# A change to a kernel

A Trainium2 kernel in Tile. Each change is traced through the code before it is run; then its result is given, and at the end why.

## The inputs

From the reference program:

~~~python
D_MODEL = 2048
BATCH = 1
SEQ = 512
DEPTH = 1
HEAD_DIM = 128
A_Q_HEADS = 8
A_KV_HEADS = 2
A_GROUP = A_Q_HEADS // A_KV_HEADS
WINDOW = 128
A_BLOCK = 128
B_HEADS = 8
GRID_W = 64
WIN_H = 8
WIN_W = 16
Q_COL_BLOCK = 16
K_COL_SPAN = Q_COL_BLOCK + WIN_W
D_FF = 5632
CONV_W = 3
ROPE_THETA = 10000.0
EPS = 1e-6
NEG = -1e30
A_Q_DIM = A_Q_HEADS * HEAD_DIM
A_KV_DIM = A_KV_HEADS * HEAD_DIM
B_DIM = B_HEADS * HEAD_DIM
IN_SPLITS = [A_Q_DIM, A_KV_DIM, A_KV_DIM, B_DIM, B_DIM, B_DIM, D_MODEL, D_MODEL]
IN_COLS = sum(IN_SPLITS)
kernel_name = "hybrid_window_gqa_natten_convglu"
_drawn_inputs = setup_inputs
def setup_inputs(seed: int = 0) -> dict:
    key = jax.random.key(seed)
    ks = jax.random.split(key, 20)
    f32 = jnp.float32
    def nrm(k, shape, scale):
        return jax.random.normal(k, shape, f32) * scale
    L = DEPTH
    return {
        "x": jax.random.normal(ks[0], (BATCH, SEQ, D_MODEL), f32),
        "norm_mix": 1.0 + nrm(ks[1], (L, D_MODEL), 0.02),
        "w_in": nrm(ks[2], (L, D_MODEL, IN_COLS), D_MODEL ** -0.5),
        "a_q_norm": 1.0 + nrm(ks[3], (L, HEAD_DIM), 0.02),
        "a_k_norm": 1.0 + nrm(ks[4], (L, HEAD_DIM), 0.02),
        "a_sink": nrm(ks[5], (L, A_Q_HEADS), 0.5),
        "b_q_norm": 1.0 + nrm(ks[6], (L, HEAD_DIM), 0.02),
        "b_k_norm": 1.0 + nrm(ks[7], (L, HEAD_DIM), 0.02),
        "b_rpb": nrm(ks[8], (L, B_HEADS, 2 * WIN_H - 1, 2 * WIN_W - 1), 0.1),
        "w_branch_a": nrm(ks[9], (L, A_Q_DIM, D_MODEL), A_Q_DIM ** -0.5),
        "w_branch_b": nrm(ks[10], (L, B_DIM, D_MODEL), B_DIM ** -0.5),
        "w_out": nrm(ks[11], (L, D_MODEL, D_MODEL), D_MODEL ** -0.5),
        "norm_ffn": 1.0 + nrm(ks[12], (L, D_MODEL), 0.02),
        "w_up": nrm(ks[13], (L, D_MODEL, 2 * D_FF), D_MODEL ** -0.5),
        "conv_w": nrm(ks[14], (L, CONV_W, 2 * D_FF), CONV_W ** -0.5),
        "conv_b": nrm(ks[15], (L, 2 * D_FF), 0.01),
        "w_down": nrm(ks[16], (L, D_FF, D_MODEL), D_FF ** -0.5),
    }
def setup_inputs(seed=0):
    import zlib
    import numpy as np
    out = dict(_drawn_inputs(seed))
    spreads = {}
    factors = {'norm_mix': 8.0,
     'a_q_norm': 8.0,
     'a_k_norm': 8.0,
     'a_sink': 8.0,
     'b_q_norm': 8.0,
     'b_k_norm': 8.0,
     'b_rpb': 6.726,
     'norm_ffn': 3.904,
     'conv_b': 7.769}
    for name, (base, spread) in spreads.items():
        noise = np.random.default_rng([zlib.crc32(name.encode()), seed]).standard_normal(out[name].shape)
        drawn = base * np.exp(spread * noise) if base else spread * noise
        out[name] = __import__('jax').numpy.asarray(drawn.astype(out[name].dtype))
    for name, factor in factors.items():
        out[name] = (out[name] * factor).astype(out[name].dtype)
    return out
~~~

## The kernel

This version passes the check below. Parts that the changes do not touch are left out, as marked.

~~~python
import math
from collections import deque
from contextlib import ExitStack
from functools import partial
import concourse.bass as bass
import concourse.tile as tile
from concourse import mybir
from concourse.masks import make_identity
from concourse._compat import with_exitstack
F32 = mybir.dt.float32
F32R = mybir.dt.float32r
AF = mybir.ActivationFunctionType
ALU = mybir.AluOpType
AX = mybir.AxisListType
PSUM = bass.MemoryType.PSUM
P = 128
D = 2048
S = 512
NT = S // P
KD = D // P
D_FF = 5632
HD = 128
EPS = 1e-6
ISQ = 1.0 / math.sqrt(HD)
KEPT = (("gffn", 16), ("conv_w", 264), ("conv_b", 88))
SMALLS = (("gqb", 1), ("gkb", 1), ("sink", 8), ("gqa", 128), ("gka", 128),
          ("cos", 256), ("sin", 256), ("mask_a", 384))
N_SLOTS, N_EXTRA, N_P, N_TR, N_QR, AHEAD = 56, 8, 8, 4, 7, 400
FILL, EDGE = 124, 120
FIRST_HEAD, BETWEEN_HEADS, AHEAD_OF_ROWS = 24, 9.5, 4
READY = (2, 4, 6, 9, 12, 15, 16, 16)
LOADS = 1, 2, 3, 5, 6, 7, 8, 9
SPLITS = 3, 4, 5, 7, 8, 9, 10, 11
AHEAD_OF_SPLITS = 5, 6, 7, 9, 10, 11, 12
C_QA, C_KVA, C_QB, C_KB, C_VB, C_GA, C_GB = 0, 1024, 1536, 2560, 3584, 4608, 6656
# ... lines 36 to 42 left out
):
    nc = tc.nc
    pool = lambda name, bufs, **kw: ctx.enter_context(tc.tile_pool(name=name, bufs=bufs, **kw))
# ... lines 46 to 48 left out
    big = pool("big", 1)
    pool("edge", 1, side="right").tile([P, EDGE], F32, tag="edge", name="edge")
    opened = {name: ExitStack() for name in ("inner", "loads", "rest")}
    def open_(stack, name, **kw):
        return opened[stack].enter_context(
            tc.tile_pool(name=name, bufs=1, reuse_waits="tile", **kw))
# ... lines 55 to 57 left out
    ffn["ahead"], ffn["limit"] = 1, -1
    extra = open_("loads", "extra", side="right")
    att = {}
    first_banks = pool("pmm", 4, space=PSUM)
    more_banks = open_("inner", "pmm1", space=PSUM)
    banks = {"mm": deque([first_banks] * 4 + [more_banks] * 4)}
    def slot(dt=F32):
        return big.tile([P, S], dt, tag="s", name="s", bufs=N_SLOTS)
    def sums_slot(j):
        if j >= N_EXTRA // 4:
            return slot(F32R)
        return extra.tile([P, S], F32R, tag="e", name="e", bufs=N_EXTRA)
    def scratch():
        return tmp["p"].tile([P, S], F32, tag="t", name="t", bufs=tmp["n"])
    def bank(tag):
        banks[tag].rotate(-1)
        bufs = 4 if tag == "mm" else N_TR
        return banks[tag][-1].tile([P, S], F32, tag=tag, name=tag, bufs=bufs)
    def dma(dst, src):
        tc.keep_in_program_order(nc.sync.dma_start(dst, src))
    def mm(o, l, r, start, stop):
        return nc.tensor.matmul(
            o, l, r, start=start, stop=stop, skip_group_check=True).ins
    gmix = const.tile([P, KD], F32, tag="gmix", name="gmix")
    dma(gmix, norm_mix)
    warm = const.tile([P, 1], F32, tag="warm", name="warm")
    nc.vector.memset(warm, 0.0)
    nc.scalar.activation(warm, warm, AF.Square)
    ident = const.tile([P, P], F32, tag="ident", name="ident")
    make_identity(nc, ident)
    mhalf = const.tile([P, 16], F32, tag="mhalf", name="mhalf")
    nc.gpsimd.memset(mhalf, -0.5)
    ones = const.tile([P, P], F32, tag="ones", name="ones")
    nc.gpsimd.memset(ones, 1.0)
    nsink = const.tile([P, 8], F32, tag="nsink", name="nsink")
    n_kept = sum(width for _, width in KEPT)
    smalls = const.tile([P, n_kept], F32, tag="smalls", name="smalls")
    fill.tile([P, FILL], F32, tag="fill", name="fill")
    part = {}
    def parts_of(held, names):
        at = 0
        for name, width in names:
            part[name] = held[:, at:at + width]
            at += width
    parts_of(smalls, KEPT)
    gffn, cb = part["gffn"], part["conv_b"]
    cw = part["conv_w"].rearrange("p (f w) -> p f w", w=3)
    def load_masks():
        masks = att["rows"].tile([P, 1184], F32, tag="masks", name="masks")
        dma(masks[:, :small_in.shape[1] - n_kept], small_in[:, n_kept:])
        parts_of(masks, SMALLS)
        for name in ("cos", "sin"):
            part[name] = part[name].rearrange("p (t f) -> p t f", t=NT)
        nc.vector.tensor_scalar(nsink, part["sink"], -1.0, None, op0=ALU.mult)
    steps, units, queue = [], [], deque()
    at = {"load": 0, "sums": 0, "prep": 0, "use": 0}
    keep = tc.keep_in_program_order
    def step(layout, w, cols, acts, evac, k0=0, nk=KD, before=None, pre=None, post=None):
        steps.append(partial(run_step, layout, nk, acts, evac, before, pre, post))
        for k in range(k0, k0 + nk, 2):
            rows = w[k * P:(k + 2) * P]
            units.append(Tiles(
                [rows[:, c:c + n].rearrange("(b p) n -> p b n", p=P) for c, n in cols], len(units)))
    def ready(phase, d):
        while at[phase] < len(units) and at[phase] <= min(at["use"] + d, ffn["limit"]):
            at[phase] += 1
            yield units[at[phase] - 1]
    def load_units(d):
        for u in ready("load", d):
            u.load()
    def prep_to(n, hooks=((), (), ()), **kw):
        for i in range(at["prep"], min(n, ffn["limit"]) + 1):
            load_units(i - at["use"])
            units[i].prep(*hooks, **kw)
            hooks = (), (), ()
            at["prep"] += 1
        run_all(*hooks)
    def run_all(*hooks):
        for works in hooks:
            for work in works:
                work()
    carried = []
    def advance(*between):
        hooks = [[*carried], [], []]
        carried.clear()
        for u in ready("sums", 2):
# ... lines 144 to 146 left out
            for place, op in zip((1, 2), ops):
                hooks[place].append(op)
            carried.extend(ops[2:])
        for place, op in enumerate(between):
            hooks[place].append(op)
        prep_to(at["use"] + 1, hooks)
        load_units(ffn["ahead"])
        make_early()
    def next_unit():
        u = units[at["use"]]
        at["use"] += 1
        return u
    def run_queued(n):
        with tc.high_priority(offset=AHEAD):
            for _ in range(min(n, len(queue))):
                queue.popleft()()
    timeline, clock = [], {"slot": 0}
    def plan(slot, work, *args):
        timeline.append((slot, len(timeline), partial(work, *args)))
    def run_planned(until):
        timeline.sort()
        with tc.high_priority(offset=AHEAD):
            while timeline and timeline[0][0] <= until:
                timeline.pop(0)[2]()
    def behind_unit():
        return tc.issue_after(last["pe"])
    def run_step(layout, nk, acts, evac, before, pre, post):
        if pre:
            pre()
        kpb, outs = 2, 4
        ps = [bank("mm") for _ in range(outs)]
        for kb in range(nk // kpb):
            if before:
                before(kb)
            u = next_unit()
            hi, lo = u.hi, u.lo
            advance()
            for o in range(outs):
                if timeline:
                    run_planned(clock["slot"])
                    clock["slot"] += 1
                for a in range(kpb):
                    k = kb * kpb + a
                    ah, al = acts[k]
                    c = slice(o * P, (o + 1) * P)
# ... lines 192 to 196 left out
                    mm(ps[o], lh, rl, False, False)
                    last["pe"] = mm(ps[o], ll, rh, False, k == nk - 1)
        for o in range(outs):
            evac(o, ps[o])
        if post:
            post()
    last = {}
    def split(src, alloc=slot, g=None):
        hi, lo = alloc(F32R), alloc(F32R)
        if g is None:
            nc.scalar.copy(hi, src)
            nc.vector.tensor_tensor(lo, src, hi.bitcast(F32), ALU.subtract)
        else:
            last["act"] = nc.scalar.activation(hi, src, AF.Copy, scale=g).ins
            last["dve"] = nc.vector.scalar_tensor_tensor(
                lo, src, g, hi.bitcast(F32), op0=ALU.mult, op1=ALU.subtract).ins
        return hi, lo
    def rs_from(ss, n, count, by, eps):
        nc.vector.tensor_scalar(ss, ss, by / count, eps, op0=ALU.mult, op1=ALU.add)
        nc.gpsimd.tensor_tensor(ss, ss, mhalf[:, :n], ALU.pow)
    def square_sum(name, k, src):
        if k == 0:
            sq = sums[name] = (
                slot() if name == "m" else tmp["p"].tile([P, S], F32, tag="sq", name="sq", bufs=1))
            nc.scalar.activation(sq, src, AF.Square)
        else:
            one = scratch()
            nc.scalar.activation(one, src, AF.Square)
            nc.vector.tensor_tensor(sums[name], sums[name], one, ALU.add)
    def row_factor(name):
        sq, b = sums[name], bank("tr" if "tr" in banks else "mm")
        for t in range(NT):
            with tc.issue_after(last["pe"]):
                nc.tensor.matmul(b[:, t:t + 1], sq[:, t * P:(t + 1) * P], ones[:, :1],
                                 start=True, stop=True)
        rs = const.tile([P, NT], F32, tag="rs" + name, name="rs")
        nc.vector.tensor_scalar(rs, b[:, :NT], 1.0 / D, EPS, op0=ALU.mult, op1=ALU.add)
        if name == "m":
            for by in (1, HD):
                rows["eps", by] = const.tile([P, NT], F32, tag=f"eps{by}", name="eps")
                nc.vector.tensor_scalar(rows["eps", by], rs, by * EPS, None, op0=ALU.mult)
        nc.gpsimd.tensor_tensor(rs, rs, mhalf[:, :NT], ALU.pow)
        def spread():
            for t in range(NT):
                dg = scratch()[:, :P]
                nc.vector.tensor_scalar(dg, ident, rs[:, t:t + 1], None, op0=ALU.mult)
                with tc.issue_after(last["pe"]):
                    nc.tensor.matmul(
                        b[:, t * P:(t + 1) * P], ones, dg, start=True, stop=True)
            row = const.tile([P, S], F32, tag="row", name="row")
            nc.scalar.copy(row, b)
            return rs, row
        return spread
    hT, h2T, rows, sums = [], [], {}, {}
    xt, squared, stage_ends = [], [], []
    def load_xT(n):
        for k in range(len(xt), len(xt) + n):
            if k == KD - 2:
                held["x"] = quad("u")
            xt.append(slot() if k < KD - 2 else held["x"][:, k % 2])
            dma(xt[k], x_t[k * P:(k + 1) * P])
    def first_loads():
        ffn["limit"] = stage_ends[0]
        load_xT(1)
        hT.append(split(xt[0], g=gmix[:, :1]))
        units[0].load(pieces=2)
        at["load"] = 1
        prep_to(0, pieces=2)
        load_xT(1)
        prep_to(1)
        load_xT(4)
    def split_hT(kb):
        done = len(hT)
        for k in range(done, READY[kb]):
            hT.append(split(xt[k], g=gmix[:, k:k + 1]))
        load_xT(min(READY[min(kb + 3, 7)] , KD) - len(xt))
        if kb == 5:
            dma(smalls, small_in[:, :n_kept])
            ffn["ahead"] = 4
        with tc.issue_after(last["act"]), tc.issue_after(last["dve"]):
            for k in range(len(squared), done):
                squared.append(square_sum("m", k, xt[k]))
        if kb == 7:
            rows["rs"], rows["m"] = row_factor("m")()
    def load_row(src):
        raw = att["rows"].tile([P, 4, HD], F32, tag="qr", name="qr", bufs=N_QR)
        dma(raw.rearrange("p h d -> p (h d)"), src)
        return raw
    def head_square(raw, nh, t, sums, by, eps):
        sq = scratch().rearrange("p (h d) -> p h d", d=HD)
        rs = sums[:, t, :nh]
        for h in range(nh):
            nc.scalar.activation(sq[:, h], raw[:, h], AF.Square, accum_out=rs[:, h:h + 1])
        rs_from(rs, nh, HD, by, eps)
    def head_norm(raw, nh, t, sums):
        nc.vector.tensor_tensor(
            raw[:, :nh], raw[:, :nh],
            sums[:, t, :nh].unsqueeze(2).to_broadcast([P, nh, HD]), ALU.mult)
    def rotary(raw, nh, g, t):
        nc.vector.tensor_tensor(
            raw[:, :nh], raw[:, :nh], g.unsqueeze(1).to_broadcast([P, nh, HD]), ALU.mult)
        r4 = raw.rearrange("p h (two f) -> p h two f", two=2)[:, :nh]
        a = scratch().rearrange("p (h two f) -> p h two f", two=2, f=HD // 2)[:, :nh]
        b = scratch().rearrange("p (h two f) -> p h two f", two=2, f=HD // 2)[:, :nh]
        cs = part["cos"][:, t].unsqueeze(1).unsqueeze(1).to_broadcast([P, nh, 2, HD // 2])
        sn = part["sin"][:, t].unsqueeze(1).unsqueeze(1).to_broadcast([P, nh, 2, HD // 2])
        nc.vector.tensor_tensor(a, r4, cs, ALU.mult)
        nc.vector.tensor_tensor(b, r4, sn, ALU.mult)
        nc.vector.tensor_tensor(r4[:, :, 0], a[:, :, 0], b[:, :, 1], ALU.subtract)
        nc.vector.tensor_tensor(r4[:, :, 1], a[:, :, 1], b[:, :, 0], ALU.add)
    def heads_T(tiles, h, g=None, grid=False):
        b = bank("tr")
        bv = b.rearrange("p (c r) -> p r c", r=8)
        for t in range(NT):
            o = bv[:, 2 * t:2 * t + 2] if grid else b[:, t * P:(t + 1) * P]
            with behind_unit():
                nc.tensor.transpose(o, tiles[t][:, h], ident)
        return split(b, g=g)
    class Rows:
        def __init__(self, src, nh, first, every, g=None, on_row=None, scaled=False):
            self.src, self.nh, self.g, self.on_row, self.scaled = src, nh, g, on_row, scaled
            self.tiles, self.loaded = [None] * NT, [None] * NT
            self.sums = small.tile([P, NT, 4], F32, tag="rq", name="rq", bufs=5)
            for t in range(NT):
                plan(first + every * t - AHEAD_OF_ROWS, self.load, t)
                plan(first + every * t, self.work, t)
        def load(self, t):
            self.loaded[t] = load_row(self.src[:, t])
        def work(self, t):
            raw, nh = self.loaded[t], self.nh
            if self.on_row:
                self.on_row(t, raw)
            by = HD if self.scaled else 1
            head_square(raw, nh, t, self.sums, by,
                        EPS if self.g is None else rows["eps", by][:, t:t + 1])
            if not self.scaled:
                head_norm(raw, nh, t, self.sums)
            if self.g is not None:
                rotary(raw, nh, part[self.g], t)
            self.tiles[t] = raw
    def split_rows(vh, vl, src, rs):
        nc.scalar.activation(vh, src, AF.Copy, scale=rs)
        nc.vector.scalar_tensor_tensor(
            vl, src, rs, vh.bitcast(F32), op0=ALU.mult, op1=ALU.subtract)
    dram = pool("dram", 1, space=bass.MemoryType.DRAM)
    out_a = [dram.tile([P, S], F32, name=f"out_a{h}") for h in range(8)]
    out_b = [dram.tile([P, S], F32, name=f"out_b{h}") for h in range(8)]
    raw_v = [dram.tile([P, 2, S], F32, name=f"raw_v{p}") for p in range(4)]
    raw_a = [dram.tile([P, NT, S], F32, name=f"raw_a{i}") for i in range(3)]
    raw_b = [dram.tile([P, NT, S], F32, name=f"raw_b{p}") for p in range(4)]
    def project_v(half, **kw):
        def evac(m, ps):
            if m % 2 == 0:
                held["v"] = quad("u")
            nc.scalar.copy(held["v"][:, m % 2], ps)
            if m % 2:
                nc.gpsimd.dma_start(raw_v[2 * half + m // 2], held["v"])
        step("f", w_in, [(C_VB + half * S, S)], hT, evac, **kw)
    def project_b(pair, **kw):
        def evac(t, ps):
            o = att["heads"].tile([P, S], F32, tag="o", name="o", bufs=2)
            nc.scalar.activation(o, ps, AF.Copy, scale=rows["rs"][:, t:t + 1])
            nc.scalar.dma_start(raw_b[pair][:, t], o)
        step("t", w_in, [(C_QB + pair * 256, 256), (C_KB + pair * 256, 256)], hT, evac,
             **kw)
    def heads_b(pair):
# ... lines 363 to 365 left out
        def load_v(h):
            held_v[h] = load_row(raw_v[pair][:, h])
        def head_v(h):
            vt = att["rows"].tile([P, S + 64], F32, tag="v", name="v", bufs=2)
            nc.vector.tensor_tensor(
                vt[:, :S].rearrange("p (c r) -> p c r", r=8),
                held_v[h].rearrange("p h d -> p (h d)").rearrange("p (r c) -> p c r", r=8),
                rows["m"].rearrange("p (r c) -> p c r", r=8), ALU.mult)
            nc.scalar.copy(vt[:, S:], vt[:, :64])
            held_v[h] = vt
        def head_v_T(h):
            b = bank("tr")
            for i in range(4):
                k0 = (S - 64, 64, 192, 320)[i]
                with behind_unit():
                    nc.tensor.transpose(
                        b[:, i * P:(i + 1) * P], held_v[h][:, k0:k0 + P], ident)
            v[h] = split(b)
        def head(dst, i, h, g):
            dst[i] = heads_T(r.tiles, h, part[g], grid=True)
        for i in range(2):
            at_v = first + (-10, -2)[i]
# ... lines 388 to 393 left out
    def heads_a():
        vh, vl = [], []
        def row_v(t, raw):
            if t % 2 == 0:
                vh.append(slot(F32R))
                vl.append(slot(F32R))
            half = slice((t % 2) * 256, (t % 2) * 256 + 256)
            split_rows(vh[-1][:, half], vl[-1][:, half],
                       raw[:, 2:].rearrange("p h d -> p (h d)"), rows["rs"][:, t:t + 1])
        def head(r, dst, h):
            dst[h] = heads_T(r.tiles, h)
        kv, k = Rows(raw_a[0], 2, 0, 2, "gka", on_row=row_v), [None] * 2
        for h in range(2):
            plan(12 + 2 * h, head, kv, k, h)
        for half in range(2):
            first = FIRST_HEAD + BETWEEN_HEADS * 4 * half
            r = Rows(raw_a[1 + half], 4, (7, 40)[half], (2, 3)[half], "gqa", scaled=True)
            q = [None] * 4
            for i in range(4):
                plan(first - 5 + 3 * i, head, r, q, i)
                head_a(half * 4 + i, first + BETWEEN_HEADS * i, q, k, (vh, vl), r.sums, i)
    BANDS = tuple(
        (max(0, j - 1) * P, (min(4, j + 2) - max(0, j - 1)) * P, 0, S, 0) for j in range(4))
    WINDOWS = (0, 256, 0, 192, 64), (64, 256, 0, S, 0), (192, 256, 0, S, 0), (256, 256, 64, S, 0)
    BAND_CHUNKS = tuple(
        (max(0, i - 1), 1, [i * P - BANDS[j][0] for j in range(max(0, i - 1), min(4, i + 2))])
        for i in range(4))
    WINDOW_CHUNKS = (0, 3, (0, P)), (0, 1, (P, 0)), (1, 1, (P, 0)), (2, 1, (P, 0))
    BAND_GROUPS, WINDOW_GROUPS = ((0, 3), (1,), (2,)), ((0, 1), (2, 3))
    class Head:
        def __init__(self, dst, at, q, k, v_at, add_bias, spans, chunks, groups, sink=None, grid=False):
            self.dst, self.q, self.k, self.v_at, self.add_bias = dst, q, k, v_at, add_bias
            self.spans, self.chunks, self.groups = spans, chunks, groups
            self.sink, self.grid, self.p, self.live, self.b = sink, grid, [], [], {}
            for n in range(2):
                plan(at + 1.5 * n, self.scores, 2 * n)
            at += BETWEEN_HEADS + 0.75
            for n in range(len(groups)):
                plan(at + 2.5 * n, self.turn, n)
                plan(at + 2.5 * n + 4, self.values, n)
        def small(self, name):
            return small.tile([P, 4], F32, tag=name, name=name)
        def scores(self, first):
# ... lines 437 to 439 left out
            for j in (first, first + 1):
# ... lines 441 to 444 left out
                kh, kl = k[0][:, k0:k0 + n], k[1][:, k0:k0 + n]
                with behind_unit():
                    mm(b[:, :n], qh, kh, True, False)
                    mm(b[:, :n], qh, kl, False, False)
                    mm(b[:, :n], ql, kh, False, True)
                s = att["p"].tile([P, 384], F32, tag="p", name="p", bufs=N_P)
                p = s[:, place:place + end - start]
                self.add_bias(j, k0 + start, end - start, b[:, start:end], p)
                nc.vector.tensor_reduce(self.nm[:, j:j + 1], p, AX.X, ALU.max, negate=True)
                if end - start < n:
                    gap = (0, place) if place else (end - start, n)
                    nc.gpsimd.memset(s[:, gap[0]:gap[1]], 0.0)
                self.p.append(s)
                self.live.append(p)
            nm, two = self.nm, slice(first, first + 2)
            if self.sink is not None:
# ... lines 461 to 476 left out
        def turn(self, n):
# ... lines 478 to 485 left out
            ph, pl = (
                att["heads"].tile([P, S], F32R, tag=tag, name=tag, bufs=2) for tag in ("ph", "pl"))
# ... lines 488 to 490 left out
        def values(self, n):
# ... lines 492 to 507 left out
            res = att["heads"].tile([P, S], F32, tag="o", name="o", bufs=2)
# ... lines 509 to 514 left out
    def head_b(h, at, q, k, v, i):
        held_bias = {}
        def load_bias():
            held_bias["b"] = att["heads"].tile([P, 640], F32, tag="bias", name="bias", bufs=2)
            dma(held_bias["b"], bias_b[:, h * 640:(h + 1) * 640])
        def add_bias(j, k0, n, ps, s):
            off = (0, 192, 192, 448)[j]
            nc.vector.scalar_tensor_tensor(
                s, ps, ISQ, held_bias["b"][:, off:off + n], op0=ALU.mult, op1=ALU.add)
# ... lines 524 to 527 left out
    def head_a(h, at, q, k, v, scale, i):
        g = h // 4
        def add_bias(j, k0, n, ps, s):
            off = k0 - j * P + P
            nc.vector.scalar_tensor_tensor(
                s, ps, scale[:, j, i:i + 1], part["mask_a"][:, off:off + n],
                op0=ALU.mult, op1=ALU.add)
        def v_at(kt):
            c = (kt % 2) * 256 + g * P
            return v[0][kt // 2][:, c:c + P], v[1][kt // 2][:, c:c + P]
        Head(out_a[h], at, lambda: q[i], lambda: k[g], v_at, add_bias,
             BANDS, BAND_CHUNKS, BAND_GROUPS, sink=h)
    early, fetched, added, windows = deque(), deque(), deque(), []
    class Product:
        def __init__(self, w, first, kept, turn):
            self.w, self.first, self.turn = w, first, turn
            self.kept = dram.tile([P, 4, 256], F32, name=f"sums{first}") if kept else None
            self.made = False
        def load(self):
            f = self.f = load_tile()
            dma(f[:, 0:2], self.w[:, 1])
            if self.made:
                dma(f[:, 2], self.w[:, 0, 0])
                dma(f[:, 3:], self.kept)
            else:
                dma(f[:, 2:4], self.w[:, 0])
        def sums(self):
            if self.made:
                return []
            f = self.f
            add = lambda *args: keep(nc.vector.tensor_tensor(*args, ALU.add))
            return [
                lambda: add(f[:, 4:2:-1], f[:, 1:3],
                            f[:, 3].unsqueeze(1).to_broadcast([P, 2, 256])),
                lambda: add(f[:, 6], f[:, 3], f[:, 1]),
                lambda: add(f[:, 5], f[:, 6], f[:, 0])]
        def fetch(self):
            if "q" in ffn:
                x = quad("uo"[len(early) % 2]).rearrange("p b (h n) -> p b h n", h=2)
                self.early = x[:, 0], x[:, 1]
            else:
                self.early = [slot().rearrange("p (h n) -> p h n", h=2) for _ in range(2)]
            for b, x in enumerate(self.early):
                keep(nc.gpsimd.dma_start(x, self.w[:, b]))
        def add(self):
            a, b = self.early
            add = lambda *args: keep(nc.vector.tensor_tensor(*args, ALU.add))
            add(a[:, 0], a[:, 0], a[:, 1])
            add(a[:, 1], a[:, 1], b[:, 1])
            add(b[:, 1], a[:, 0], b[:, 1])
            add(b[:, 0], b[:, 1], b[:, 0])
        def store(self):
            for i, o in enumerate(self.early):
                keep(nc.scalar.dma_start(self.kept[:, 2 * i:2 * i + 2], o))
            self.made = True
        def prep(self, *hooks):
            forms = []
            for b, (tag, n) in enumerate((("a", 4), ("b", 3))):
                run_all(hooks[b])
                at = 28 if self.turn and b else 16
                hi, lo = (
                    ffn[tag].tile(
# ... lines 590 to 599 left out
    def load_tile():
        return ffn["f"].tile(
            [P, ffn["width"], 256], F32, tag="f", name="f", bufs=ffn["bufs"])
    def make_early():
        u, wide = at["use"], "q" in ffn
        while added and u - added[0][1] >= 1 + wide:
            added.popleft()[0].store()
        if fetched and u - fetched[0][1] >= 2:
            e = fetched.popleft()[0]
            e.add()
            added.append((e, u))
        if early and any(a <= u < b - 4 and u % n for a, b, n in windows):
            early[0].fetch()
            fetched.append((early.popleft(), u))
    def quad(tag):
        return ffn["q"].tile([P, 2, S], F32, tag=tag, name=tag, bufs=2)
    def form_sums(src):
        y = src.rearrange("p j (t n) -> p (j t) n", t=2)
        one, two = (scratch().rearrange("p (t n) -> p t n", t=2) for _ in range(2))
        t = one[:, 0], one[:, 1], two[:, 0], two[:, 1]
        keep(nc.vector.tensor_tensor(
            one, y[:, 3::-3], y[:, 1].unsqueeze(1).to_broadcast([P, 2, 256]), ALU.subtract))
        keep(nc.vector.tensor_tensor(t[2], t[0], y[:, 0], ALU.add))
        keep(nc.vector.tensor_tensor(t[3], t[2], y[:, 2], ALU.subtract))
        return y, one, two
    def forms(src):
        y, one, two = form_sums(src)
        all_ = y[:, 0], y[:, 2], two[:, 1], one[:, 1], one[:, 0], two[:, 0], y[:, 3]
        res = [slot(F32R) for _ in all_]
        for i in (0, 1, 6, 4, 3, 5, 2):
            v, o = all_[i], res[i]
            nc.scalar.copy(o[:, :256], v)
            nc.vector.tensor_tensor(o[:, 256:], v, o[:, :256].bitcast(F32), ALU.subtract)
        return [(o[:, :256], o[:, 256:]) for o in res]
    def products(w, pairs, acts, evac, before=None, after=None, kept=(), total=None, layout="f"):
        n = len(pairs)
        def run():
            ps = []
            for i in range(n):
                if before:
                    before(i)
                u = next_unit()
                for f in (0, 1, 2, 3, 5, 6, 4) if i == n - 1 else range(7):
                    if i == 0:
                        ps.append(bank("mm"))
                    (wh, wl), (ah, al) = u.parts[f], acts[i][f]
                    for m in range(2):
# ... lines 647 to 651 left out
                        mm(o, lh, rl, False, False)
                        last["pe"] = mm(o, ll, rh, False, i == n - 1 and m == 1)
                advance(*(combine(ps, evac, total) if i == n - 1 else ()))
                run_queued(1)
                if after:
                    after(i)
        steps.append(run)
        for i in range(n):
            u = Product(w[pairs[i]], len(units), i in kept, i == 0)
            units.append(u)
            if i in kept:
                early.append(u)
    class Tiles:
        at = 0, 32
        def __init__(self, w, first):
            self.w, self.first = w, first
        def load(self, pieces=1):
            self.f = load_tile()[:, :4]
            view, c = self.f.rearrange("p (b c) n -> p b (c n)", b=2), 0
            for w in self.w:
                n = w.shape[-1]
                for b in range(pieces):
                    b = slice(b, 2 if pieces == 1 else b + 1)
                    dma(view[:, b, c:c + n], w[:, b])
                c += n
        def sums(self):
            return []
        def prep(self, *hooks, pieces=1):
            hi, lo = (
                ffn["a"].tile(
                    [P, 1024 + 32], F32R, tag=f"{half}a{self.first % 2}",
                    name="w" + half, bufs=1)[:, o:o + 1024].rearrange(
                        "p (f n) -> p f n", f=4)
                for half, o in zip("hl", self.at))
            n = 4 // pieces
            for c in range(0, 4, n):
# ... lines 688 to 693 left out
    class TilesByHalves(Tiles):
        at = 16, 16
    def tiles_by_halves(w, pairs, acts, evac, before=None, after=None):
        n = len(pairs)
        def run():
            ps = [bank("mm") for _ in range(4)]
            for i in range(n):
                if before:
                    before(i)
                u = next_unit()
                y = [acts[i][j] for j in (0, 7, 1, 6)]
                for m in range(4):
                    c = slice(m * P, (m + 1) * P)
                    for b in range(2):
                        first, last = i == b == 0, i == n - 1 and b == 1
                        wh, wl = u.hi[:, b, c], u.lo[:, b, c]
                        for t in range(2):
                            o, (ah, al) = ps[m][:, t * 256:(t + 1) * 256], y[2 * b + t]
                            mm(o, wh, ah, first and t == 0, False)
                            mm(o, wh, al, False, False)
                            mm(o, wl, ah, False, last and t == 1)
                advance()
                run_queued(1)
                if after:
                    after(i)
            evac(ps)
        steps.append(run)
        for i in range(n):
            units.append(TilesByHalves([w[pairs[i]]], len(units)))
    def combine(ps, evac, total=None):
        q1, q2, q4, q5, q7, q6, q3 = [p.rearrange("p (m n) -> p m n", m=2) for p in ps]
        v = lambda: scratch().rearrange("p (m n) -> p m n", m=2)
        top, low, p1, v2 = quad("u"), quad("u"), v(), v()
        left, right = slice(0, 256), slice(256, 512)
        add = lambda *args: keep(nc.vector.tensor_tensor(*args))
        four = low[:, :, right] if total is None else v()
        def one():
            keep(nc.scalar.copy(p1, q1))
            add(top[:, :, left], q2, p1, ALU.add)
            keep(nc.scalar.copy(four, q5))
            if total is None:
                keep(nc.scalar.copy(low[:, :, left], q4))
            else:
                a, b = total
                add(low[:, :, left], q4, b[:, :, left], ALU.subtract)
                add(top[:, :, left], top[:, :, left], a[:, :, left], ALU.add)
                add(low[:, :, right], four, b[:, :, right], ALU.subtract)
                add(four, four, a[:, :, right], ALU.add)
        def two():
            add(v2, p1, q6, ALU.subtract)
            add(p1, v2, four, ALU.add)
            add(top[:, :, right], q3, p1, ALU.add)
            if total is not None:
                evac(0, top)
            keep(nc.vector.scalar_tensor_tensor(
                v2, q7, -1.0, v2, op0=ALU.mult, op1=ALU.subtract))
        def three():
            both = low.rearrange("p m (t n) -> p m t n", t=2)
            for m in (slice(0, 2),) if total is None else (slice(0, 1), slice(1, 2)):
                add(both[:, m], v2[:, m].unsqueeze(2).to_broadcast([P, m.stop - m.start, 2, 256]),
                    both[:, m], ALU.subtract)
            evac(top, low) if total is None else evac(1, low)
        return one, two, three
    def begin_rows():
        opened["loads"].close()
        ffn["f"], ffn["bufs"], ffn["width"] = open_("rest", "f2", side="right"), 3, 4
        ffn["ahead"], ffn["limit"] = 3, stage_ends[1]
        att["tmp"] = open_("rest", "tmp2", side="right")
        att["rows"] = open_("rest", "rows", side="right")
        load_masks()
        prep_to(at["use"] + 1)
        load_units(2)
        heads_a()
        for pair in range(4):
            heads_b(pair)
        run_planned(-1)
    def begin_attention():
        opened["inner"].close()
        del ffn["q"], ffn["b"]
        tmp["p"], tmp["n"] = att["tmp"], 4
        att["heads"] = open_("rest", "heads", side="right")
        att["p"] = open_("rest", "p", side="right")
        banks["mm"] = deque([first_banks])
        banks["tr"] = deque([open_("rest", "ptr", space=PSUM)])
    def end_attention():
        run_planned(math.inf)
        opened["rest"].close()
        again = lambda name, **kw: ctx.enter_context(
            tc.tile_pool(name=name, bufs=1, reuse_waits="tile", **kw))
        ffn["f"], ffn["bufs"], ffn["width"] = again("f3", side="right"), 4, 7
        ffn["ahead"], ffn["limit"] = 4, len(units) - 1
        ffn["q"] = again("q3", side="right")
        ffn["b"] = again("wb3")
        tmp["p"], tmp["n"] = again("tmp3", side="right"), 3
        del banks["tr"]
        banks["mm"] = deque([first_banks] * 4 + [again("pmm3", space=PSUM)] * 4)
        load_units(2)
    ra, merged, oa, ob, hf, held = {}, [None] * KD, [], [], [], {}
    gate_a, gate_b = (
        [dram.tile([P, 2, S], F32, name=f"gate_{n}{j}") for j in range(KD // 2)] for n in "ab")
    def form_h(j):
        a, b = xt[2 * j], xt[2 * j + 1]
        for i, x in enumerate((a, b)):
            keep(nc.scalar.activation(x, x, AF.Copy, scale=gmix[:, 2 * j + i:2 * j + i + 1]))
        left, right = slice(0, 256), slice(256, 512)
        add = lambda *args: keep(nc.vector.tensor_tensor(*args))
        add(b[:, right], b[:, right], a[:, right], ALU.subtract)
        add(a[:, right], a[:, left], a[:, right], ALU.subtract)
        add(a[:, left], a[:, left], b[:, right], ALU.add)
        add(b[:, left], a[:, left], b[:, left], ALU.subtract)
        highs, lows = ((sums_slot(j), sums_slot(j)) for _ in range(2))
        for hi, lo, x in zip(highs, lows, (a, b)):
            keep(nc.scalar.copy(hi, x))
            add(lo, x, hi.bitcast(F32), ALU.subtract)
        half = lambda k, c: (hT[2 * j + k][0][:, c], hT[2 * j + k][1][:, c])
        both = lambda i, c: (highs[i][:, c], lows[i][:, c])
        hf.append([half(0, left), half(1, left), both(1, left), both(0, right),
                   both(1, right), both(0, left), half(1, right)])
    def load_parts(src):
        hi, lo = slot(F32R), slot(F32R)
        dma(lo.bitcast(F32), src)
        return hi, lo
    def split_parts(hi, lo):
        raw = lo.bitcast(F32)
        nc.scalar.copy(hi, raw)
        nc.vector.tensor_tensor(lo, raw, hi.bitcast(F32), ALU.subtract)
    def gate_products(blk, **kw):
        dst, c = (gate_a, gate_b)[blk // 4], C_GA + blk * 512
        def evac(*halves):
            def row_factor_on(u):
                keep(nc.vector.tensor_tensor(
                    u, u, rows["m"].unsqueeze(1).to_broadcast([P, 2, S]), ALU.mult))
            def store():
                for i, u in enumerate(halves):
                    keep(nc.scalar.activation(u, u, AF.Sigmoid))
                    nc.gpsimd.dma_start(dst[2 * (blk % 4) + i], u)
            queue.extend((wait, wait, partial(row_factor_on, halves[0]),
                          partial(row_factor_on, halves[1]), store))
        products(columns(c), range(KD // 2), hf, evac, **kw)
    def columns(c):
        return w_in[:, c:c + 512].rearrange("(d b p) (h n) -> d p b h n", b=2, p=P, h=2)
    def row_products(i, c, **kw):
        def evac(*halves):
            for h, u in enumerate(halves):
                dst = raw_a[i][:, :, h * 256:(h + 1) * 256].rearrange("p (t m) n -> p m t n", m=2)
                src = u.rearrange("p m (t n) -> p m t n", t=2)
                for m in range(2):
                    nc.gpsimd.dma_start(dst[:, m], src[:, m])
        products(columns(c), range(KD // 2), hf, evac, layout="t", **kw)
    def parts_behind(src, dst, first):
        def before(kb):
            n = 2 * (kb - first)
            if 0 <= n < 8:
                dst.extend(load_parts(o) for o in src[n:n + 2])
            for parts in dst[max(0, n - 2):max(0, n)]:
                split_parts(*parts)
        return before
    def branch_a(blk):
        def before(kb):
            if kb == 1:
                for m in range(4 * blk, 4 * blk + 4):
                    ra[m] = slot()
                    nc.gpsimd.dma_start(ra[m], gate_a[m // 2][:, m % 2])
            if blk == 3 and kb == 2:
                end_attention()
            if blk == 3:
                parts_behind(out_b, ob, 0)(kb)
        def evac(o, ps):
            m = 4 * blk + o
            nc.vector.tensor_tensor(ra[m], ps, ra[m], ALU.mult)
        step("f", w_branch_a, [(blk * 512, 512)], oa, evac, nk=8, before=before)
    def branch_b(blk):
        def before(kb):
            if blk == 0:
                parts_behind(out_b, ob, 0)(kb + 4)
            if kb == 1:
                for j in range(2):
                    held[j] = quad("a")
                    nc.gpsimd.dma_start(held[j], gate_b[2 * blk + j])
        def evac(o, ps):
            m = 4 * blk + o
            s, r = held[o // 2][:, o % 2], ra[m]
            nc.vector.tensor_tensor(s, ps, s, ALU.mult)
            nc.vector.tensor_tensor(r, r, s, ALU.add)
            merged[m] = split(r)
        step("f", w_branch_b, [(blk * 512, 512)], ob, evac, nk=8, before=before)
    project_v(0, pre=first_loads, before=split_hT)
    project_v(1, before=form_h)
    for blk in range(8):
        gate_products(blk)
    for i, c in enumerate((C_KVA, C_QA, C_QA + 512)):
        row_products(i, c, after=(
            lambda u: begin_rows() if u == 7 else None) if i == 2 else None)
    stage_ends.append(len(units) - 1)
    windows.append((len(units) + 1, len(units) + 44, 2))
    for pair in range(4):
        project_b(pair, pre=begin_attention if pair == 0 else None,
                  before=parts_behind(out_a, oa, 2) if pair == 3 else None)
    for blk in range(4):
        branch_a(blk)
    stage_ends.append(len(units) - 2)
    windows.append((len(units) - 2, len(units) + 48, 3))
    for blk in range(4):
        branch_b(blk)
    x2, h2, scaled = [None] * KD, {}, {}
    total = [dram.tile([P, 2, S], F32, name=f"total{j}") for j in range(KD // 2)]
    def scale_pair(j):
        scaled[j] = quad("a")
        for i in range(2):
            m = 2 * j + i
            nc.scalar.activation(scaled[j][:, i], x2[m], AF.Copy, scale=gffn[:, m:m + 1])
    def form_pair(j):
        if j not in scaled:
            scale_pair(j)
        h2[j] = forms(scaled.pop(j))
    def project_out(n):
        def pre():
            for m in range(4 * n, 4 * n + 4):
                x2[m] = slot()
                dma(x2[m], x_t[m * P:(m + 1) * P])
        def before(kb):
            if n == 1 and kb in (2, 5):
                form_pair(0 if kb == 2 else 1)
            if n == 2 and kb == 3:
                scale_pair(2)
                scale_pair(3)
            if n == 3 and kb in (2, 4, 6):
                form_pair({2: 2, 4: 3, 6: 4}[kb])
        def evac(o, ps):
            m = 4 * n + o
            nc.vector.tensor_tensor(x2[m], ps, x2[m], ALU.add)
            nc.gpsimd.dma_start(total[m // 2][:, m % 2], x2[m])
            square_sum("f", m, x2[m])
        step("f", w_out, [(n * 512, 512)], merged, evac, pre=pre, before=before)
    for n in range(4):
        project_out(n)
    pairs_ff = D_FF // 256
    act = [dram.tile([P, 8, 256], F32, name=f"act{j}") for j in range(pairs_ff)]
    def scale(u):
        keep(nc.vector.tensor_tensor(
            u, u, rows["f"].unsqueeze(1).to_broadcast([P, 2, S]), ALU.mult))
    class Conv:
        def __init__(self, u, idx):
            self.u, self.idx = u, idx
        def middle(self):
            u, self.o, first = self.u, quad("o"), quad("a")
            for m in range(2):
                i = self.idx + m
                keep(nc.scalar.activation(
                    self.o[:, m], u[:, m], AF.Identity, bias=cb[:, i:i + 1], scale=cw[:, i, 1:2]))
                keep(nc.scalar.activation(first[:, m], u[:, m], AF.Copy, scale=cw[:, i, 0:1]))
            keep(nc.gpsimd.dma_start(
                self.o[:, :, 1:], first[:, :, :S - 1], accum_op=ALU.add))
        def last(self):
            third = quad("a")
            for m in range(2):
                keep(nc.scalar.activation(
                    third[:, m], self.u[:, m], AF.Copy, scale=cw[:, self.idx + m, 2:3]))
            keep(nc.gpsimd.dma_start(
                self.o[:, :, :S - 1], third[:, :, 1:], accum_op=ALU.add))
# ... lines 954 to 957 left out
    FORM_OF = 0, 7, 1, 6, 4, 3, 5, 2
    VALUES, SUMS = (0, 2), (4, 6)
    def load_act(part, n, blocks=None):
        if 0 <= n < len(parts[part]):
            if n == len(acts[part]):
                acts[part].append(([None] * 8, deque()))
            for b in blocks or (2, 4, 6, 0):
                o = slot(F32R)
                c = slice(0, 512) if b or not part else slice(256, 512)
                dma(o[:, c].bitcast(F32), act[parts[part][n]][:, b:b + (c.stop - c.start) // 256])
                acts[part][n][1].append((b, o, c))
    def split_act(part, n, count=4):
        if 0 <= n < len(parts[part]):
            forms, raws = acts[part][n]
            for _ in range(count):
# ... lines 973 to 975 left out
                else:
                    hi = slot(F32R)
                keep(nc.scalar.copy(hi, lo[:, c].bitcast(F32)))
                keep(nc.vector.tensor_tensor(
# ... lines 980 to 983 left out
    def up(s):
        def evac(gate, val):
            g, v = Conv(gate, 2 * s), Conv(val, 44 + 2 * s)
            made = []
            def silu():
                keep(nc.scalar.activation(g.o, g.o, AF.Silu))
            def out_part():
                keep(nc.vector.tensor_tensor(v.o, g.o, v.o, ALU.mult))
                made.extend(form_sums(v.o))
            def store():
                y, one, two = made
                for o, x in ((0, y), (4, one), (6, two)):
                    keep(nc.scalar.dma_start(act[s][:, o:o + x.shape[1]], x))
            one, two, three = (unfinished.popleft() for _ in range(3))
            queue.extend((
                wait, lambda: (one(), scale(gate)), two,
                lambda: (three(), g.middle(), scale(val)), v.middle, wait, g.last, v.last))
            unfinished.extend((silu, out_part, store))
        def before(i):
            if s == 0 and i in (0, 2, 4):
                form_pair(5 + i // 2)
            if s == 0 and i == 4:
                rows["f"] = row_factor("f")
            if s == 0 and i == 7:
                rows["f"] = rows["f"]()[1]
            if s == pairs_ff - 1:
                load_act(0, i - 1, VALUES)
        def after(i):
            if s == pairs_ff - 1:
                split_act(0, i - 6, 2)
        view = w_up.rearrange("(d b p) (h n) -> d p b h n", b=2, p=P, h=2)
        products(view[:, :, :, :, s * 256:(s + 1) * 256], range(KD // 2), h2, evac,
                 before=before, after=after,
                 kept={0: range(8), pairs_ff - 1: (2, 3, 7)}.get(s, (2,)))
    def down(n, *run):
        part, pairs, held = run[0], [j for p in run for j in parts[p]], []
        class forms_at:
            def __getitem__(self, i):
                k = len(parts[part])
                return acts[run[i // k]][i % k][0] if len(run) > 1 and i < k else (
                    acts[run[-1]][i - (len(pairs) - len(parts[run[-1]]))][0])
        def before(i):
            if n == part == 0:
                load_act(0, i, SUMS)
# ... lines 1028 to 1033 left out
            if run[-1] == 2 and i == len(pairs) - 4:
                for j in range(2):
                    held.append(quad("ao"[j]))
                    dma(held[j], total[2 * n + j])
        def after(i):
            if n == part == 0:
                if i < 5:
                    split_act(0, i + 2, 2)
                split_act(0, i - 2, 2)
            elif part == 0 and n == 1 and i in (1, 2):
                split_act(0, i + 4, 2)
            elif len(run) > 1 and i in SPLITS:
                split_act(run[1], SPLITS.index(i))
        def evac(*results):
            for j, r in enumerate(results):
                nc.gpsimd.dma_start(total[2 * n + j], r, accum_op=ALU.add)
        def evac_total(j, r):
            for m in range(2):
                queue = (nc.sync, nc.scalar)[m] if n == 3 else nc.gpsimd
                row = (4 * n + 2 * j + m) * P
                queue.dma_start(out[row:row + P], r[:, m])
        def evac_plain(ps):
            res = quad("u"), quad("u")
            for m in range(4):
                keep(nc.scalar.copy(res[m // 2][:, m % 2], ps[m]))
            evac(*res)
# ... lines 1060 to 1074 left out
def kernel(**inputs):
# ... lines 1076 to 1082 left out
    half = HD // 2
# ... lines 1084 to 1089 left out
    def col_mask(j, k0, n):
        qc = 16 * j + np.arange(P)[:, None] // 8
        kc = k0 + np.arange(n)[None, :]
        cs = np.clip(qc - 8, 0, 48)
        return (kc >= cs) & (kc < cs + 16)
# ... lines 1095 to 1123 left out
    args = [nc.dram_tensor(n, v.shape, mybir.dt.from_np(v.dtype), kind="ExternalInput").ap()
            for n, v in arrays.items()]
    args.append(nc.dram_tensor("out_x", (D, S), F32, kind="ExternalOutput").ap())
# ... lines 1127 to 1131 left out
~~~

## The check

Each version is built for the chip and then run in the instruction-level simulator with its race detector on. The run must end, and the outputs must be finite and agree with the reference within bounds. A version can fail by a data race, a semaphore race, a deadlock, NaN or inf, wrong values, a read of memory that it has not written, or a refusal by the build. The simulator fills memory that was never written with NaN and refuses most reads of bytes that still belong to an earlier tile. Tile gives a tile its slot at its first write; tiles of one tag take their slots in the order in which the code first writes them, while other ready work may be reordered; a deadlock over slots is found when the kernel is built.

## Change 1, to the kernel above

~~~diff
--- before.py
+++ after.py
@@ -276,8 +276,6 @@
         with tc.issue_after(last["act"]), tc.issue_after(last["dve"]):
             for k in range(len(squared), done):
                 squared.append(square_sum("m", k, xt[k]))
-        if kb == 7:
-            rows["rs"], rows["m"] = row_factor("m")()
     def load_row(src):
         raw = att["rows"].tile([P, 4, HD], F32, tag="qr", name="qr", bufs=N_QR)
         dma(raw.rearrange("p h d -> p (h d)"), src)
@@ -788,9 +786,15 @@
         del banks["tr"]
         banks["mm"] = deque([first_banks] * 4 + [again("pmm3", space=PSUM)] * 4)
         load_units(2)
-    ra, merged, oa, ob, hf, held = {}, [None] * KD, [], [], [], {}
+    ra, merged, oa, ob, hf, held = {}, [None] * KD, [], [], {}, {}
     gate_a, gate_b = (
         [dram.tile([P, 2, S], F32, name=f"gate_{n}{j}") for j in range(KD // 2)] for n in "ab")
+    def before_gates(kb):
+        if kb == 1:
+            rows["m"] = row_factor("m")
+        if kb == 3:
+            rows["rs"], rows["m"] = rows["m"]()
+        form_h((kb - 1) % 8)
     def form_h(j):
         a, b = xt[2 * j], xt[2 * j + 1]
         for i, x in enumerate((a, b)):
@@ -807,7 +811,7 @@
             add(lo, x, hi.bitcast(F32), ALU.subtract)
         half = lambda k, c: (hT[2 * j + k][0][:, c], hT[2 * j + k][1][:, c])
         both = lambda i, c: (highs[i][:, c], lows[i][:, c])
-        hf.append([half(0, left), half(1, left), both(1, left), both(0, right),
+        hf[j] = ([half(0, left), half(1, left), both(1, left), both(0, right),
                    both(1, right), both(0, left), half(1, right)])
     def load_parts(src):
         hi, lo = slot(F32R), slot(F32R)
@@ -878,7 +882,7 @@
             merged[m] = split(r)
         step("f", w_branch_b, [(blk * 512, 512)], ob, evac, nk=8, before=before)
     project_v(0, pre=first_loads, before=split_hT)
-    project_v(1, before=form_h)
+    project_v(1, before=before_gates)
     for blk in range(8):
         gate_products(blk)
     for i, c in enumerate((C_KVA, C_QA, C_QA + 512)):
~~~

### Trace

1. The diff in order.
   - `split_hT` loses the call `rows["rs"], rows["m"] = row_factor("m")()` at kb == 7. This touches one "mm" bank, `sums["m"]`, the const tiles `rsm`, `eps1`, `eps128` and `row`, and four scratch tiles.
   - `hf` changes from a list to a dict.
   - New `before_gates(kb)` builds the row factor at kb 1, spreads it at kb 3, and calls `form_h((kb - 1) % 8)`. It touches `xt`, the "s" and "e" tags and the "u" quad.
   - `form_h` stores `hf[j] = (...)` instead of appending.
   - `project_v(1)` uses `before_gates` as its hook.

2. Trips of the new hook. `run_step` has nk = 16 and kpb = 2, so kb runs 0 to 7 and `before(kb)` precedes each unit. The `form_h` argument is 7 at kb 0, 0 at kb 1, 1 at kb 2, and so on up to 6 at kb 7. Every j from 0 to 7 is formed once. The order changes from 0..7 to 7, 0, 1, ..., 6.

3. Does the dict break a reader? `products` reads `acts[i][f]` inside `run`, and the gate steps run after `project_v(1)`. All eight keys exist by then. The extra parentheses still hold a list of seven pairs. This closes.

4. Are all squares present when the sum is used? `READY` makes `len(hT)` 16 at kb 6. At kb 7 of `project_v(0)`, `done` is 16 and the remaining squares of `xt` are issued. `row_factor("m")` follows in program order at kb 1 of `project_v(1)`. `form_h(7)` overwrites `xt[14]` and `xt[15]` at kb 0, after their squares were traced, so the write-after-read dependency keeps the squares on the old values. This closes.

5. Does anybody read `rows` too early? `evac` of `project_v` does `nc.scalar.copy(held["v"][:, m % 2], ps)` and reads nothing of `rows`. `rows["m"]` is a function between kb 1 and kb 3 and is replaced by the row tile at kb 3. Its first consumer is `row_factor_on`, queued from the gate evac. `rows["rs"]` and `rows["eps", by]` are read by later planned work. The names are written in time.

6. Banks. `project_v(0)` takes four from `first_banks`, and `project_v(1)` takes four from `more_banks`. The row factor at kb 1 takes one from `first_banks`, whose former owner, `ps[0]` of `project_v(0)`, is evacuated by a scalar copy. The first gate step then takes three from `first_banks` and four from `more_banks`, released by the second evac. No waiting cycle shows. The small matmuls sit in their own bank, so no accumulation group of `project_v(1)` has its `has_written` bits cleared, as the Trainium skill's PSUM page describes for `first_mm`.

7. The "u" quads, bufs = 2. `held["x"]` holds `xt[14:16]`. The two `held["v"]` tiles of `project_v(0)` can use the other slot in turn, after the `gpsimd` store of the first. In the changed order `held["x"]` has its last access at kb 0, earlier than before. This only relieves the tag.

8. The "s" tag, `N_SLOTS` = 56. Before `project_v(1)` the holders are 32 `hT` tiles (16 pairs), 14 `xt` tiles (k < 14) and the square sum, 47 in all. `sums_slot(j)` takes from `extra` for j 0 and 1, and four slots from `big` for j from 2 to 7.

9. Old order as calibration. With the square sum gone the count is 46. After j 0 and 1 four `xt` slots are free: 42. Each of j 2..6 adds four and frees two: 44, 46, 48, 50, 52. Then j 7 adds four and frees none in this tag, because its inputs lie in the quad: exactly 56. So the old order puts the one trip that frees nothing last, and no trip needs more than 56.

10. New order. kb 0, j 7: 47 + 4 = 51. kb 1: the square sum leaves after the four small matmuls (50), and j 0 frees two (48). kb 2, j 1: 46. j 2: 50 at most, then 48. j 3: 50. j 4: 52. kb 6, j 5: 56 at most, then 54. At kb 7, j 6, the holders are 32 `hT`, 20 tiles of forms 7, 2, 3, 4 and 5, and `xt[12]` and `xt[13]`: 54.

11. Is four more really needed at once, given that a slot is taken at first write? The loop is `for hi, lo, x in zip(highs, lows, (a, b))`. The copy into `hi` of a makes 55, and `add(lo, x, hi...)` makes 56. That was the last read of `xt[12]`, so it leaves: 55. The copy into `hi` of b makes 56. The next write, `lo` of b, needs a 57th, while its own input `x` is `xt[13]`, which cannot be released before that instruction has read it.

12. Can another holder leave first? Each `hT` pair is referenced by `hf` through `half(0, left)`, `half(1, left)` or `half(1, right)`, and each `highs`/`lows` tile through `both`. They are read by all eight gate steps and by three `row_products` steps. Those come later, and the first gate step at i = 6 reads `hf[6]`, which includes the missing `lo`. Its seven banks cannot be combined before that, and the later steps need banks from it. The last readers of all 52 tiles therefore stand behind the blocked write. `hi` and `lo` of a and `hi` of b are in the same position, and `xt[13]` waits on the write itself. Reordering other ready work opens no slot, since the "s" tag is first written in code order. The cycle is closed on printed lines; the omitted lines inside `products` only spell out the matmuls.

13. Remaining place: the deferred `spread` uses four scratch tiles at kb 3, each released after its matmul; `form_h` uses no scratch. Const tags `rsm`, `eps1` and `eps128` have one tile each. Nothing else arises.

14. Weighing. The dict, the row factor's names, the bank and the quad all hold. The rotated order moves the trip that frees no slot to the front, so the last trip asks for 57 of 56 "s" slots at the `lo` of `xt[13]`, with every holder waiting on that very write. This holds on any schedule and is found when slots are assigned at build time. The forecast is a slot deadlock.

Verdict before the run: it deadlocks (chance of passing: 4 in 100).

### Result

The version deadlocked.

~~~text
DeadlockException: Deadlock detected!
Tile f_1122 (needed by I-1123, InstDMACopy from kernel.py::77) is waiting for a slot of tag 'f' (without tag= or offset=, a tile's tag is its name) of pool 'f1' (bufs=4); all of that tag's slots are held by f_1027, f_876, f_923, f_975.
Tile s_1011 (needed by I-1015, InstTensorTensor from kernel.py::803) is waiting for a slot of tag 's' (without tag= or offset=, a tile's tag is its name) of pool 'big' (bufs=56); all of that tag's slots are held by s_1008, s_1009, s_1010, s_237, s_238, s_270, s_271, s_312, s_313, s_316, s_317, s_359, s_360, s_363, s_364, s_369, s_409, s_410, s_413, s_414, s_417, s_418, s_458, s_459, s_462, s_463, s_466, s_467, s_509, s_510, s_513, s_514, s_517, s_518, s_567, s_568, s_661, s_662, s_663, s_664, s_819, s_820, s_821, s_822, s_864, s_865, s_866, s_867, s_909, s_910, s_911, s_912, s_956, s_957, s_95 [cut]
If the tiles on a line above must be live at the same time, raise bufs= for their tag or give some of them another tag.
  line 1131, in kernel: with tile.TileContext(nc, schedule_with_timeline_sim=True) as tc:
~~~

## Trying a fix

Steps 11 and 12 found it: `s_1011`, needed by tensor-tensor `I-1015`, is the last `lo`, and the cut holder list shows `s_1008` to `s_1010` beside it. `f_1122`, in pool `f1`, is the stalled load behind. Only j 7 last fits 56 slots.

~~~diff
--- before.py
+++ after.py
@@ -795,5 +795,5 @@
         if kb == 3:
             rows["rs"], rows["m"] = rows["m"]()
-        form_h((kb - 1) % 8)
+        form_h(kb)
     def form_h(j):
         a, b = xt[2 * j], xt[2 * j + 1]
~~~

With the square sum alive, j 0 goes from 47 slots to 45; the sum then leaves and j 1 brings 42. Trips 2 to 6 end at 44, 46, 48, 50 and 52, and j 7 fills exactly 56. The row factor stays at kb 1 and 3. The "u" quad of `xt[14]` and `xt[15]` is held until kb 7, before the evac that wants it. The remaining risk is the moved row factor's bank and scratch, both released in time on the printed lines. Chance of passing: 92 in 100.

The patched version passed the check.

The run confirms the patched order: no slot deadlock, no race, values within bounds, with the row factor still at kb 1 and kb 3; it was not run on a chip. The patch cures the fault for the check and adds no wait of its own. It gives up the rotation, so j 7 is again formed last. The dict `hf` stays, though the restored order no longer needs it. The run does not test another order.

## Why change 1 failed

The rule comes from the code's counts and the message. The eight trips must end with 32 `hT` tiles and 24 sums and differences in tag "s", which is all of its 56 slots. A trip from 2 to 6 therefore cannot come last, since it needs its four new tiles before its second `xt` input is free, and trips 0 and 1 have to free their inputs before the end. The calls in rising order protected the passing kernel.

On a chip. The build stops while the instructions are being ordered, so no program exists and nothing reaches a chip.

The trace in hindsight. Step 11 decided it, and its count of 54 before j 6 holds when recounted. The message settles which write starves and that the `hT` tiles are still held. Step 12 touched lines left out of `products`, but its readers follow from `acts[i][f]` and the printed `hf` lists. The failing build stopped before it could test the deferred row factor, the bank or the quad; the patched version, which keeps that deferral, passed.

To carry over. When a change reorders trips that take and free slots of one tag unequally, recount the holders trip by trip, write by write, against `bufs`. Here the trip that freed nothing had to come last.
